# A change to a kernel

A Trainium2 kernel in raw Bass. Each change is traced through the code before it is run; then its result is given, and at the end why.

## The inputs

From the reference program:

~~~python
D_MODEL = 1024
BATCH = 1
SEQ = 256
DEPTH = 2
GRID_W = 64
CTX_LEN = 256
N_EVEN = (DEPTH + 1) // 2
N_ODD = DEPTH // 2
MIX_WIDTH = D_MODEL
DA_HEADS = 4
DA_DK = 64
DA_DV = 2 * DA_DK
MLA_HEADS = 4
MLA_NOPE = 128
MLA_ROPE = 64
MLA_V = 128
MLA_Q_LORA = 256
MLA_KV_LORA = 128
EV_IN = 3 * DA_HEADS * 2 * DA_DK + MLA_Q_LORA + MLA_KV_LORA + MLA_ROPE
NA_HEADS = 16
NA_DH = 64
NA_KH = 8
NA_KW = 16
D_FF = -(-8 * D_MODEL // (3 * 256)) * 256
ROPE_THETA = 10000.0
Q_BLOCK = 128
EPS = 1e-6
NEG_INF = -1e30
CHUNK = 64
PE_DIM = 256
M_HEADS = 4
M_DK = 256
M_DV = 256
M_QK = M_HEADS * M_DK
M_V = M_HEADS * M_DV
CONV_K = 4
R_HEADS = 4
R_DK = 256
R_DV = 512
R_QK = R_HEADS * R_DK
R_V = R_HEADS * R_DV
ROPE_BASE = 10000.0
D_FF_2 = 4 * D_MODEL
IN_SIZES = (M_QK, M_QK, M_V, M_V, M_HEADS, M_HEADS, R_QK, R_QK, R_V, R_V, D_MODEL, D_MODEL)
N_IN = M_QK * 2 + M_V * 2 + M_HEADS * 2 + R_QK * 2 + R_V * 2 + D_MODEL * 2
F_GATE_OFFSET = M_QK * 2 + M_V * 2 + M_HEADS
def setup_inputs(seed=0):
    out = dict(first_inputs(seed))
    for name, value in second_inputs(seed + 1).items():
        if name != "x":
            out[name + "_2"] = value
    return out
def setup_inputs(seed=0):
    import zlib
    import numpy as np
    out = dict(_drawn_inputs(seed))
    spreads = {}
    factors = {'da_q_g': 5.784,
     'da_k_g': 5.042,
     'da_lq1': 200.0,
     'da_lk1': 3.212,
     'da_lq2': 3.305,
     'mla_q_a_g': 8.0,
     'mla_kv_a_g': 5.48,
     'mla_q_g': 8.0,
     'mla_k_g': 8.0,
     'mla_kr_g': 8.0,
     'na_q_g': 8.0,
     'na_k_g': 8.0,
     'na_rpb': 5.832,
     'conv_b_2': 8.0,
     'm_norm_g_2': 3.234,
     'r_norm_g_2': 3.182,
     'b_ff2_2': 3.392,
     'norm3_g_2': 21.02,
     'b_ff1_2': 3.148}
    for name, (base, spread) in spreads.items():
        noise = np.random.default_rng([zlib.crc32(name.encode()), seed]).standard_normal(out[name].shape)
        drawn = base * np.exp(spread * noise) if base else spread * noise
        out[name] = __import__('jax').numpy.asarray(drawn.astype(out[name].dtype))
    for name, factor in factors.items():
        out[name] = (out[name] * factor).astype(out[name].dtype)
    return out
~~~

## The kernel

This version passes the check below. Parts that the changes do not touch are left out, as marked.

~~~python
import itertools
from contextlib import ExitStack
import numpy as np
import concourse.bass as bass
from concourse import mybir
ALU = mybir.AluOpType
ACT = mybir.ActivationFunctionType
F32 = mybir.dt.float32
F32R = mybir.dt.float32r
AX_X = mybir.AxisListType.X
P = 128
D = 1024
KD = D // P
SEQ = 256
# ... lines 15 to 21 left out
NA_ROWS = SEQ // GRID_W
# ... lines 23 to 26 left out
R_H = 4
# ... lines 28 to 41 left out
EARLY_TABS = 264
RING = 4
# ... lines 44 to 55 stand in the diff
        out[name] = (at, at + n)
        at += n
    return out, at
def tables():
    s, n = spans(TABS)
    t = np.zeros((P, n), np.float32)
    def put(name, a):
        t[:a.shape[0], s[name][0]:s[name][1]] = a.reshape(a.shape[0], -1)
# ... lines 64 to 75 left out
    put("cosT", np.cos(ang2))
    put("sinT", np.sin(ang2))
    p = np.arange(P)
    s_of = np.concatenate([np.zeros(256), np.full(128, 128)])[None, :] + p[:, None]
    t_of = np.concatenate([np.arange(256), np.arange(128, 256)])[None, :] + 0 * p[:, None]
    lg = np.log(1.0 - np.exp2(-5.0 - np.arange(R_H)))
# ... lines 82 to 88 stand in the diff
        self.sem, self.name, self.plan, self.count = sem, name, plan, 0
    def now(self, *step, by=1):
        self.count += by
        self.plan[(self.name, step)] = self.count
        return self.sem, by
    def after(self, *step):
        return self.sem, self.plan.get((self.name, step), 1)
    def alias(self, *step):
        self.plan[(self.name, step)] = self.count
# ... lines 98 to 103 left out
        for _ in range(2 if m < 3 else 1):
# ... lines 105 to 115 left out
def attention_units(v):
# ... lines 117 to 136 left out
    for pair in range(NA_H // 2):
        for t in range(TX):
# ... lines 139 to 141 left out
            na.append(dict(scores=[([a[r, pair, q] for a in v["nqT"]], [a[r, pair, :] for a in v["nkT"]]) for r in rows],
                           bias=v["rel"][pair // 4][:, t, 2 * (pair % 4):2 * (pair % 4) + 2, :], rows=rows,
                           value=[[v["nv"][:, j, h] for j in range(4)] for h in heads], out=(pair, q)))
# ... lines 145 to 151 stand in the diff
            return ctx.enter_context(nc.sbuf_tensor(name, shape, F32))
        def ev(name):
            return Event(ctx.enter_context(nc.semaphore(name)), name, plan)
# ... lines 155 to 161 left out
        def place(name, n, dt=F32, at=None):
            start = cursor[0] if at is None else at
            if at is None:
                cursor[0] += -(-n // 8) * 8
            assert cursor[0] <= arena_floats, name
            return nc.alloc_sbuf_tensor_at(name, [P, n], dt, offset=base + 4 * start), start
# ... lines 168 to 177 stand in the diff
        xnr_, _ = place("xn_r", 4 * D, F32R, xn_at)
        G, g_at = place("G", 4096)
        G_r, _ = place("G_r", 4096, F32R, g_at)
        SCR, scr_at = place("SCR", 2048)
        SCR_r, _ = place("SCR_r", 2048, F32R, scr_at)
        colt = place("colt", ncols)[0]
        rowt = place("rowt", nrows)[0]
# ... lines 185 to 192 stand in the diff
        modc = [bias_[:, l * 96:l * 96 + 96].rearrange("p (k c) -> p k c", c=2) for l in range(2)]
        mod_bias = bias_[:, 192:288].rearrange("p (l k) -> p l k", l=2)
        stat = place("stat", 216)[0]
        small = place("small", 64)[0]
        bgate = place("bgate", 4)[0][0:4, :].rearrange("p (l g) -> p l g", l=2)
        n_big = 12288
        BIG, big_at = place("BIG", n_big)
        BIGR, _ = place("BIGR", n_big, F32R, big_at)
# ... lines 201 to 203 left out
        PS = ctx.enter_context(nc.psum_tensor("PS", [P, 8, 512], F32))
# ... lines 205 to 208 left out
        def tab(name, parts=P):
            return tabt[0:parts, ts[name][0]:ts[name][1]]
# ... lines 211 to 213 left out
        hT = {4: pair_of((xhi_, xlo_), 512, KD), 2: pair_of((xhi_, xlo_), 256, KD)}
# ... lines 215 to 219 left out
        rstd_col = [stat[:, 8 + t:9 + t] for t in range(2)]
# ... lines 221 to 253 left out
        cond = bias_[:, 544:544 + KD * COND_W].rearrange("p (k c) -> p k c", c=COND_W)
        yT_na = pair_of((xhi_[:, 0:2048], xhi_[:, 2048:4096]), 256, 8)
# ... lines 256 to 265 stand in the diff
        hr = [free_a[:, 2048:4096], free_b[:, 2048:4096]]
        ymT = pair_of((bigr(4096, 2048), bigr(6144, 2048)), 256, 8)
# ... lines 268 to 274 stand in the diff
        pw = big(9216, 2048).rearrange("p (k t) -> p k t", k=KD)
        pe_gate = SCR[:, 0:1024].rearrange("p (b s t) -> p b s t", b=2, s=2)
# ... lines 277 to 283 left out
        shifted, pT_ready, wgate_ready = ev("shifted"), ev("pT_ready"), ev("wgate_ready")
        out_done = ev("out_done")
        vec_chain, act_chain = ev("vec_chain"), ev("act_chain")
        projected = ev("projected")
        stored = ev("stored")
# ... lines 289 to 302 left out
        scored, max_ready, exp_ready, probs_ready = ev("scored"), ev("max_ready"), ev("exp_ready"), ev("probs_ready")
        probs_turned, probsT_ready, attended, y_out = ev("probs_turned"), ev("probsT_ready"), ev("attended"), ev("y_out")
        y_ready = ev("y_ready")
        unit_acted, qk_ready, qk_ready_act = ev("unit_acted"), ev("qk_ready"), ev("qk_ready_act")
# ... lines 307 to 313 stand in the diff
            return modc[l][:, kind * 8 + k, who:who + 1]
        def copy_plan():
            plan_ = {}
            def add(key, nb, tiles, dst, width=P, kind="plain"):
                plan_[key] = (nb, tiles, width, dst, kind)
# ... lines 319 to 362 left out
        def _(pe):
            reader = {}
            state = {"c": 0, "b": 0, "m": 0, "unturned": None}
            split = []
            def claim(*banks):
                for b in banks:
                    if b in reader:
                        pe.wait_ge(*reader.pop(b))
            def take_raw(st, l):
# ... lines 372 to 374 left out
                pe.wait_ge(*w_in[c % RING].after(c))
# ... lines 376 to 386 left out
            def ends(mm, c, st, l, j, g=0):
                mm.then_inc(*projected.now(st, l, j, g))
                plan[("last chunk", st, l, j)] = c
            def product(o, lhs, rhs, start, stop, group=False):
                more = dict(skip_group_check=True) if group else {}
                pe.matmul(o, lhs[0], rhs[0], start=start, stop=False, **more)
                pe.matmul(o, lhs[0], rhs[1], start=False, stop=False, **more)
                return pe.matmul(o, lhs[1], rhs[0], start=False, stop=stop, **more)
# ... lines 395 to 525 left out
            def root_of_parts(key):
                acc, _, sq = sums[2]
# ... lines 528 to 584 left out
            def attend(at_start, at_step):
# ... lines 586 to 597 left out
                def turn_probs(ph, u):
                    _, b, _, slot = attention_banks(ph, u)
# ... lines 600 to 607 left out
                def values(ph, u):
# ... lines 609 to 613 left out
                    for j in range(n):
                        pT_, val = probT[ph][:, u % 2, j * P:(j + 1) * P], d["value"][j]
# ... lines 616 to 684 left out
            def mod_chunk():
# ... lines 686 to 694 left out
                first = i == 0 and kg == 0
# ... lines 696 to 833 left out
            def scores_pair(l, kind, h, qkT):
                b = 4 if kind == "m" else 4 + h % 2
                claim(b)
                for s in range(2):
                    cols = slice(0, 256) if s == 0 else slice(256, 384)
                    for j in range(2):
                        mm = pe.matmul(PS[:, b, cols], qkT[:, 8 + 2 * h + j, s * P:(s + 1) * P],
# ... lines 841 to 851 stand in the diff
                claim(6, 7)
# ... lines 853 to 864 stand in the diff
                lhs = tokens(hT[2])
                for j in range(4):
                    if j == 0:
                        project_feat("mqk", l, 1, hT[2], freed=evicted("mqk", l), side=0, need=copied(("n1", l)), deep=[0])
                        project_tok("mv", l, 1, KD, lhs, biased=True, side=1, deep=[0])
                        sum_of_squares(("n1", l), 2, True)
                    project_feat("mqk", l, 1, hT[2], freed=evicted("mqk", l), n0=j, side=0, need=None if j else copied(("n1", l)),
                                 deep=None if j else [1])
                    if j == 0:
# ... lines 874 to 884 stand in the diff
                        pe.wait_ge(*gate_scan.after(l))
                        claim(5)
                        for i in range(2):
                            for t in range(2):
                                mm = pe.transpose(PS[:, 5, (2 * i + t) * 4:(2 * i + t) * 4 + 4],
                                                  gt[:, 4 * i, t * P:(t + 1) * P], ident[0:4, 0:4])
                        mm.then_inc(*gate_turned.now(l))
                        reader[5] = gate_cols.after(l)
                    project_tok("mv" if j < 2 else "mo", l, 1, KD, lhs, n0=j % 2, biased=True, side=1,
                                deep=None if j else [1])
                project_feat("rqk", l, 4, hT[2], freed=evicted("rqk", l))
                pe.wait_ge(*qk_ready_act.after("m", l, 3))
                for h in range(R_H):
# ... lines 898 to 906 stand in the diff
                    turn(("ym", l), 4, 2, lambda b, t: hm[t][:, b * P:(b + 1) * P],
                         ready=lambda t: y_ready.after("ym", l), b0=4 * g)
                for h in range(R_H):
                    scores_pair(l, "r", h, rqkT)
# ... lines 911 to 919 stand in the diff
                def turn_mg(g):
                    turn(("mg", l), 4, 2, lambda b, t: merged[:, t, b * P:(b + 1) * P],
                         ready=lambda t: stored.after("w_br", l, g, 0), b0=4 * g)
                project_tok("w_bm", l, 2, KD, tokens(ymT), need=copied(("ym", l)), between=at_steps({2: lambda: turn_yr(0)}))
                turn_yr(1)
                project_tok("w_br", l, 2, 16, tokens(yrT), need=copied(("yr", l), 16),
# ... lines 926 to 929 left out
                for part in range(2):
# ... lines 931 to 933 left out
                    for nb in range(2):
                        for kg in range(4):
# ... lines 936 to 938 left out
                            for s in range(4):
# ... lines 940 to 946 left out
                                if part == 1 and kg == 3 and at:
                                    mm.then_inc(*projected.now("ff2", l, nb, s // 2))
# ... lines 949 to 951 left out
                            else:
                                mm.then_inc(*projected.now(("chunk", c)))
# ... lines 954 to 956 left out
                for b in range(4):
# ... lines 958 to 963 left out
                    mm.then_inc(*projected.now("w_pe", l, 0, b))
# ... lines 965 to 973 left out
        def _(sp):
            def first(st, l):
                return plan.get(("first chunk", st, l), -9)
            sp.dma_start(colt[:, :], cols_d).then_inc(*cols_in.now(by=16))
            sp.dma_start(ring[:, 0, :], chunks_d[0]).then_inc(*w_in[0].now(0, by=16))
            sp.dma_start(tabt[:, 0:EARLY_TABS], tabs_d[:, 0:EARLY_TABS]).then_inc(*ident_in.now(by=16))
            sp.dma_start(mod_bias, modb_d).then_inc(*modb_in.now(by=16))
            for c in range(1, n_chunks):
                if c == 2:
                    sp.dma_start(X[:, 0, :, :], x_d).then_inc(*x_in.now(by=16))
                    sp.dma_start(X[:, 1, :, :], ctx_d).then_inc(*x_in.now(by=16))
                if c == 2 * len(MOD_PARTS[0][0]) + 3:
                    sp.dma_start(tabt[:, EARLY_TABS:], tabs_d[:, EARLY_TABS:]).then_inc(*tab_in.now(by=16))
                    sp.dma_start(rowt[:, :], rows_d.partition_broadcast(P)).then_inc(*tab_in.now(by=16))
                    sp.dma_start(wgate[:, :], wgate_d).then_inc(*wgate_in.now(by=16))
                    sp.dma_start(bgate[:, :, :], bgate_d).then_inc(*wgate_in.now(by=16))
                if c >= RING:
                    sp.wait_ge(*projected.after("used", c - RING))
                for part in range(2):
                    if c == first("w_out", 1) + 1 + part:
                        sp.wait_ge(*(projected.after("od_kv", 1, 3, 1) if part else turned.after("nak", 7)))
                        heads = slice(part * 8, part * 8 + 8)
                        for t in range(TX):
                            for half in range(2):
                                row0 = NA_KH - 1 - (2 * t + half)
                                src = rel_d[:, heads, row0:row0 + NA_ROWS, :].rearrange("q h i c -> q h (i c)")
                                sp.dma_start(v["rel"][part][64 * half:64 * half + 64, t], src
                                             ).then_inc(*rel_in[part].now(by=16))
                for l in range(2):
                    if c == first("mqk", l) + RING:
                        sp.wait_ge(*(x_ready.after("ffn_out", 1, 1, 1) if l == 0 else x_ready.after("pe_g", 0, 1, 1)))
# ... lines 1005 to 1010 stand in the diff
                    if b == 0:
                        sp.wait_ge(*x_ready.after("ffn_out", 1, 1, 1))
                    if b >= 2:
                        sp.wait_ge(*stored.after("bias", b - 2))
                    sp.dma_start(bias_ring[:, b % 2, :], brows_d[b:b + 1, :].partition_broadcast(P)
                                 ).then_inc(*bias_in[b % 2].now(b, by=16))
            for part in range(4):
                sp.wait_ge(*normed.after("out", 2 * part + 1))
                sp.dma_start(out[:, 512 * part:512 * part + 512], xn_[:, 512 * part:512 * part + 512]
                             ).then_inc(*out_done.now(by=16))
            sp.wait_ge(out_done.sem, out_done.count)
        @block.scalar
        def _(act):
            def link(ins, e=act_chain, *key):
                ins.then_inc(*e.now(*key))
                act.wait_ge(e.sem, e.count)
# ... lines 1027 to 1029 left out
            def split_to(last):
                while state["split"] < min(last + 1, len(chunks)):
# ... lines 1032 to 1034 left out
                    act.wait_ge(*w_in[n % RING].after(n))
                    if i >= HI_RING:
                        act.wait_ge(*projected.after("used", chunks[i - HI_RING]))
                    act.activation(w_hi[:, i % HI_RING, :], ring[:, n % RING, :], ACT.Copy).then_inc(*hi_ready.now(n))
# ... lines 1039 to 1044 left out
            def copy_turned(key, b0=0, nb=None):
                blocks, tiles, width, dst, kind = copies[key]
                for b in range(b0, b0 + (nb or blocks)):
                    src = PS[:, turn_bank(key, b), 0:tiles * P]
                    if kind in ("plain", "one"):
                        if b % 2 or kind == "one":
                            act.wait_ge(*turned.after(key, b))
                            act.activation(dst(b), src, ACT.Copy).then_inc(*copied_s.now(key, b))
                    elif kind == "parts":
                        act.wait_ge(*turned.after(key, b))
                        act.activation(dst(b)[0], src, ACT.Copy).then_inc(*copied_s.now(key, b))
            def square(key, tiles, k):
                acc, _, sq = sums[tiles]
                if k >= 3:
                    act.wait_ge(*x_summed.after(key, k - 2))
                dst = sq[k % 2] if k else acc
# ... lines 1061 to 1087 left out
            def norm_mod(key, tiles, part, middle=None):
                l, kind = key[1], 0 if key[0] == "mix" else 3
                act.wait_ge(*mods_ready.after(l, part))
                def high(k):
                    act.wait_ge(*full_ready.after(key, k))
                    act.activation(hT[tiles][0][:, k, :], full[tiles][:, k, :], ACT.Copy).then_inc(*copied_s.now(key, k))
# ... lines 1094 to 1109 left out
            def attend(at_start, at_step):
                probT = {ph: probsT[ph].rearrange("p (b k) -> p b k", b=2) for ph in ("da", "mla")}
                def exps(ph, u):
                    d = units[ph][u]
                    s, _, _, slot = attention_banks(ph, u)
                    top, total, _ = stat_cols(ph, u)
                    act.wait_ge(*max_ready.after(ph, u))
                    for i in range(len(d["scores"])):
                        ins = act.activation(probs[ph][:, slot, i, 0:d["nk"]], PS[:, s + i, 0:d["nk"]], ACT.Exp,
                                             bias=stat[:, top + i:top + i + 1],
# ... lines 1120 to 1135 left out
            def attend_pairs():
                us = units["na"]
                probT = probsT["na"].rearrange("p (b i k) -> p b i k", b=2, i=2)
                def exps(u):
                    s = pair_banks(u)[0]
                    for i in range(2):
# ... lines 1142 to 1145 left out
                        act.activation(probs["na"][:, u % 2, i, :], PS[:, s + i, :], ACT.Exp,
                                       bias=stat[:, 192 + k:193 + k],
# ... lines 1148 to 1279 left out
            first = place_of[plan["first chunk", "w_out", 0]]
# ... lines 1281 to 1320 left out
            for k in range(KD):
                act.wait_ge(*scaled.after(("ffn", 1), k))
                act.activation(hT[2][0][:, k, :], full[2][:, k, :], ACT.Identity,
                               bias=modc[1][:, 24 + k, 0:1]).then_inc(*copied_s.now(("ffn", 1), k))
# ... lines 1325 to 1332 left out
            for l in range(2):
# ... lines 1334 to 1339 left out
                for j in range(4):
# ... lines 1341 to 1345 left out
                    for s in range(4):
                        at = 1024 * (j % 2) + 256 * s
                        ins = act.activation(conv_in[:, s, 3:259], SCR[:, at:at + 256], ACT.Identity,
                                             bias=col("b_mqk")[:, l * 16 + j * 4 + s:l * 16 + j * 4 + s + 1])
                    link(ins, unit_acted, "mqk", l, j, 0)
                    for s in range(4):
                        ch = j * 4 + s
                        ins = act.activation(mqkT[:, ch, :], conv_in[:, s, 0:256], ACT.Identity,
                                             bias=col("conv_b")[:, l * 16 + ch:l * 16 + ch + 1],
# ... lines 1355 to 1369 left out
                for j in range(4):
                    split_to(place_of[plan["last chunk", "rqk", l, j]] + AHEAD + (j < 3))
                    act.wait_ge(*scaled.after("rqk", l, j))
                    for s in range(4):
                        ins = act.activation(rope_in[:, s, :], rope_in[:, s, :], ACT.Identity,
                                             bias=col("b_rqk")[:, l * 16 + j * 4 + s:l * 16 + j * 4 + s + 1])
# ... lines 1376 to 1417 left out
                for j in range(8):
# ... lines 1419 to 1423 left out
                    for s in range(4):
                        o = SCR[:, 1024 * pair + 256 * s:1024 * pair + 256 * s + 256]
                        ins = act.activation(o, o, ACT.Identity,
                                             bias=col("b_ff1")[:, l * 32 + j * 4 + s:l * 32 + j * 4 + s + 1])
# ... lines 1428 to 1449 left out
        def _(dve):
            def link(ins, e=vec_chain, *key):
                ins.then_inc(*e.now(*key))
                dve.wait_ge(e.sem, e.count)
# ... lines 1454 to 1467 left out
            def copy_turned(key, b0=0, nb=None):
                blocks, tiles, width, dst, kind = copies[key]
                for b in range(b0, b0 + (nb or blocks)):
                    src = PS[:, turn_bank(key, b), 0:tiles * P]
# ... lines 1472 to 1479 left out
            def split(pair, src):
                link(dve.tensor_copy(pair[0], src))
                return dve.tensor_tensor(pair[1], src, pair[0].bitcast(F32), ALU.subtract)
            def add_square(key, tiles, k):
                acc, _, sq = sums[tiles]
# ... lines 1485 to 1554 left out
            def rms_sums(key, x4, sq, by_act=False):
                _, t, g, d = x4.shape
# ... lines 1557 to 1564 left out
            def rms_scale(key, x4, gains):
                _, t, g, d = x4.shape
# ... lines 1567 to 1592 left out
            def attend(at_start, at_step):
# ... lines 1594 to 1600 left out
                def norms(ph, u):
                    if ph == "mla":
                        return
                    _, o, r = stat_cols(ph, u)
# ... lines 1605 to 1612 left out
                def outs(ph, u):
                    d, b = units[ph][u], attention_banks(ph, u)[2]
                    _, o, r = stat_cols(ph, u)
# ... lines 1616 to 1643 left out
                        ins = dve.tensor_tensor_reduce(near, near, us[u]["bias"][:, i, :], 1.0, stat[:, k + i:k + i + 1], ALU.add, ALU.max,
                                                       stat[:, k + i:k + i + 1])
# ... lines 1646 to 1674 left out
            def modulation(l, part):
# ... lines 1676 to 1681 left out
                for j0 in runs:
                    n = next(i for i in range(1, 13) if j0 + i not in js)
                    m = modc[l][:, 4 * j0:4 * (j0 + n), :]
                    bias = mod_bias[:, l, 4 * j0:4 * (j0 + n)].unsqueeze(2).to_broadcast([P, 4 * n, 2])
# ... lines 1686 to 1737 left out
            def store(st, l, n, groups, dst, n0=0):
                for j in range(n0, n0 + n):
                    if st != "ev_in":
                        lo_for(st, l, j)
                    for g in range(groups):
                        pair = (j * groups + g) % 2
                        o = dst(j, g)
                        dve.wait_ge(*projected.after(st, l, j, g))
                        dve.tensor_copy(o, pair_view(pair)[:, :, 0:o.shape[2]]).then_inc(*stored.now(st, l, j, g))
            def swiglu(l, tiles, key):
# ... lines 1748 to 1750 left out
                for part, n in enumerate(FF_PARTS[l]):
                    for j in range(n0, n0 + n):
# ... lines 1753 to 1757 left out
                        for i in range(1 if l else 2):
# ... lines 1759 to 1762 left out
                            if l:
                                up = SCR[:, 1024 + unit % 2 * 512:1536 + unit % 2 * 512]
                                for a, o in ((0, s), (1, up)):
# ... lines 1766 to 1769 left out
                                    ins.then_inc(*stored.now("ffn_in", 1, j, a))
                                dve.wait_ge(stored.sem, stored.count)
# ... lines 1772 to 1778 left out
                            dve.wait_ge(*projected.after("ffn_in", l, j, u))
# ... lines 1780 to 1801 left out
            ev = place_of[plan["first chunk", "ev_in", 0]]
            norm_mod(("mix", 0), 4, KD, (0, 0), None, lambda: lo_to(ev))
# ... lines 1804 to 1810 stand in the diff
                 lam_logit)
            def ev_store(j):
# ... lines 1813 to 1820 left out
            dve.wait_ge(stored.sem, stored.count)
# ... lines 1822 to 1902 left out
            dve.wait_ge(stored.sem, stored.count)
# ... lines 1904 to 1922 left out
            def biased(st, l, n, dst, n0=0, side=None):
                for j in range(n0, n0 + n):
                    b = state["b"]
                    state["b"] += 1
                    lo_for(st, l, j)
                    dve.wait_ge(*projected.after(st, l, j, 0))
# ... lines 1929 to 1936 stand in the diff
                link(dve.memset(small[:, 16:17], 0.0), sums_ready, "hm", l)
                dve.wait_ge(*root_ready.after("hm", l))
                link(dve.reciprocal(stat[:, 152:160], stat[:, 144:152]))
                for t in range(2):
                    for h in range(R_H):
                        i = t * R_H + h
# ... lines 1943 to 1950 left out
                dve.wait_ge(*tok_acted.after("mo", l, 1, 0))
# ... lines 1952 to 1976 left out
            def merge_m(l, j):
                dve.wait_ge(*projected.after("w_bm", l, j, 0))
# ... lines 1979 to 1981 left out
                dve.tensor_tensor(merged[:, :, cols], pair_view(j), gm[:, :, cols],
                                  ALU.mult).then_inc(*stored.now("w_bm", l, j, 0))
            def wide(buf):
                return lambda j: buf[:, :, j * 512:(j + 1) * 512]
            for l in range(2):
                lo_to(place_of[plan["first chunk", "mqk", l]] + 3)
                inverse_root(("n1", l), 2, True)
                rstd = sums[2][1]
                def scale(st, j, bank, o):
                    lo_for(st, l, j)
                    dve.wait_ge(*projected.after(st, l, j, 1))
                    dve.tensor_tensor(o, PS[:, bank:bank + 2, :].rearrange("p b (s t) -> p (b s) t", s=2),
                                      bc(rstd, [P, 4, 256]), ALU.mult).then_inc(*scaled.now(st, l, j))
# ... lines 1995 to 1999 left out
                for j in range(4):
                    conv_scale(j)
                    lo_to(place_of[plan["last chunk", "mqk", l, j]] + AHEAD + 1)
# ... lines 2003 to 2009 stand in the diff
                        link(ins)
                        link(dve.scalar_tensor_tensor(gt[:, 2, :], gt[:, 1, :], -1.0, gt[:, 1, :], ALU.mult, ALU.max), gate_abs, l)
                    dve.wait_ge(*tap_ready.after(l, j))
                    for k in range(1, 4):
# ... lines 2014 to 2017 left out
                            ins = dve.scalar_tensor_tensor(o, conv_ins[j % 2][:, s, k:k + 256], wk, o, ALU.mult, ALU.add)
# ... lines 2019 to 2025 stand in the diff
                        link(dve.scalar_tensor_tensor(gt[:, 1, :], gt[:, 1, :], 0.0, gt[:, 2, :], ALU.min, ALU.subtract))
                        link(dve.memset(gt[:, 4, :], 0.0))
                        link(dve.tensor_tensor_scan(gt[:, 2, :], gt[:, 1, :], gt[:, 4, :], 0.0, ALU.add, ALU.add))
                        link(dve.tensor_tensor(gt[:, 0, :], gt[:, 0, :], gt[:, 2, :], ALU.subtract))
# ... lines 2030 to 2036 stand in the diff
                for j in range(4):
                    scale("rqk", j, 2 * (j % 2), SCR[:, 0:1024].rearrange("p (s t) -> p s t", s=4))
                    if j < 3:
                        lo_to(place_of[plan["last chunk", "rqk", l, j]] + AHEAD + 1)
                    dve.wait_ge(*unit_acted.after("rqk", l, j, 0))
# ... lines 2042 to 2049 left out
                    ins.then_inc(*qk_ready.now("rqk", l, j, 0))
# ... lines 2051 to 2053 left out
                mask = tab("mask")
# ... lines 2055 to 2075 left out
                    link(ins, y_out, "r", l, h)
                def r_out(h):
# ... lines 2078 to 2092 stand in the diff
                    biased("rv", l, 1, wide(rv), h)
                    if h >= 1:
                        m_out(h - 1)
                biased("rg", l, 1, wide(rg))
                m_out(R_H - 1)
                norm_m(l)
                biased("rg", l, 3, wide(rg), 1)
                decay = tab("decay").rearrange("p (h n) -> p h n", h=R_H)
                for h in range(R_H):
                    dve.wait_ge(*scored.after("r", l, h))
# ... lines 2103 to 2133 left out
                for j in range(2):
# ... lines 2135 to 2140 left out
                    dve.wait_ge(*projected.after("w_br", l, j, 0))
# ... lines 2142 to 2147 left out
                def update(st, key, add):
                    dve.wait_ge(x_ready.sem, x_ready.count)
                    before = []
                    for j in range(2):
                        for i in range(2):
                            if i == 0:
                                lo_for(st, l, j)
                            dve.wait_ge(*projected.after(st, l, j, i))
# ... lines 2156 to 2231 left out
def lay_out(i):
# ... lines 2233 to 2293 left out
    wg = i["w_in_2"][:, :, 4096:4104].reshape(2, KD, P, 8).transpose(2, 0, 1, 3).reshape(P, -1)
# ... lines 2295 to 2302 left out
def kernel(**inputs):
    import concourse.bacc as bacc
    from concourse.bass_utils import run_bass_kernel_spmd
    arrays = lay_out({k: np.asarray(a) for k, a in inputs.items()})
    plan = {}
# ... lines 2308 to 2314 stand in the diff
~~~

## The check

Each version is built for the chip and then run in the instruction-level simulator with its race detector on. The run must end, and the outputs must be finite and agree with the reference within bounds. A version can fail by a data race, a semaphore race, a deadlock, NaN or inf, wrong values, a read of memory that it has not written, or a refusal by the build. The simulator fills memory that was never written with NaN and refuses most reads of bytes that still belong to an earlier tile.

## Change 1, to the kernel above

~~~diff
--- before.py
+++ after.py
@@ -44,12 +44,15 @@
 HI_RING = 3
 AHEAD = HI_RING - 1
 REL_W = 2 * GRID_W - 1
+MV_W = 256 + 1
+X_HALF = 4096 + 2 * R_H
+GATE_COLS = 2 * KD * 4 * R_H
 COLS = [("cond", 2 * KD), ("mix_g", 2 * KD), ("ffn_g", 2 * KD), ("n1", 2 * KD), ("n2", 2 * KD), ("n3", 2 * KD),
         ("b_mqk", 32), ("b_rqk", 32), ("conv_w", 128), ("conv_b", 32), ("b_ff1", 64), ("b_ff2", 2 * KD), ("fin_g", KD)]
 ROWS = [("da_q_g", 64), ("da_k_g", 64), ("lq", 128), ("lk", 128), ("da_out_g", 128), ("mla_q_a_g", 256),
         ("mla_kv_a_g", 128), ("mla_q_g", 192), ("mla_k_g", 128), ("mla_kr_g", 64), ("na_q_g", 64), ("na_k_g", 64)]
 TABS = [("ident", 128), ("sel_c", 2 * PACK), ("ones", 128), ("cos", 64), ("sin", 64), ("cosT", 256), ("sinT", 256),
-        ("decay", 4 * 384), ("mask", 384), ("sel_h", 4 * 128)]
+        ("decay", 4 * 384), ("mask", 384)]
 def spans(items):
     at, out = 0, {}
     for name, n in items:
@@ -82,7 +85,6 @@
     put("decay", np.stack([np.where(t_of >= s_of, np.exp((t_of - s_of) * g), 0.0) for g in lg], 1))
     put("mask", np.where(t_of >= s_of, 0.0, NEG))
     put("ones", np.ones((P, P)))
-    put("sel_h", np.repeat(np.eye(R_H)[:, :, None], P, 2))
     return t
 class Event:
     def __init__(self, sem, name, plan):
@@ -145,7 +147,7 @@
     phases["da"], phases["mla"], phases["na"] = da, mla, na
     return phases
 def build_program(nc, plan, ins, out):
-    x_d, ctx_d, chunks_d, cols_d, rows_d, tabs_d, modb_d, rel_d, brows_d, bgate_d, wgate_d, nrows_d, pT_d = ins
+    x_d, ctx_d, chunks_d, cols_d, rows_d, tabs_d, modb_d, rel_d, brows_d, bgate_d, wgate_d, nrows_d, pT_d, u_d = ins
     ctx = ExitStack()
     with ctx:
         def sb(name, shape):
@@ -168,10 +170,11 @@
         raw_, raw_at = place("raw", RING * CHUNK)
         wlo_, _ = place("w_lo", RING * CHUNK, F32R, raw_at)
         whi_, _ = place("w_hi", HI_RING * CHUNK, F32R)
-        xboth_, xhi_at = place("x_hi_lo", 8192, F32R)
-        xhi_, xlo_, xlo_at = xboth_[:, 0:4096], xboth_[:, 4096:8192], xhi_at + 4096
+        xboth_, xhi_at = place("x_hi_lo", 2 * X_HALF, F32R)
+        xhi_, xlo_, xlo_at = xboth_[:, 0:4096], xboth_[:, X_HALF:X_HALF + 4096], xhi_at + X_HALF
         free_a, _ = place("free_a", 4096, F32, xhi_at)
         free_b, _ = place("free_b", 4096, F32, xlo_at)
+        mv_, _ = place("mv", 2 * R_H * MV_W, F32, xhi_at + 2048)
         X_ = place("X", 4 * D)[0]
         X = X_[:, :].rearrange("p (w k t) -> p w k t", w=2, k=KD)
         xn_, xn_at = place("xn", 4 * D)
@@ -185,8 +188,8 @@
         gt = rowt[0:4, 0:1280].rearrange("p (a t) -> p a t", a=5)
         tabt = place("tabt", ntabs)[0]
         wgate = place("wgate", 128)[0]
-        wgh = place("wgate_hi", 128, F32R)[0]
-        wgl = place("wgate_lo", 128, F32R)[0]
+        wg_ = place("wgate_hi_lo", GATE_COLS + 32, F32R)[0]
+        wg = wg_[:, 0:GATE_COLS].rearrange("p (l h g k c) -> p l h g k c", l=2, h=2, g=2, k=KD)
         pT = place("pT", 512)[0]
         bias_ = place("bias_ring", 2 * NC_)[0]
         bias_ring = bias_[:, :].rearrange("p (b n) -> p b n", b=2)
@@ -256,10 +259,11 @@
         units = attention_units(v)
         mqkT = big(0, 4096).rearrange("p (c t) -> p c t", c=16)
         rg = big(0, 4096).rearrange("p (t c) -> p t c", t=2)
+        u_rows = xn_[:, 2048:3072].rearrange("p (h t) -> p h t", h=R_H)
         conv_ins = [big(4096 + 1040 * i, 1036).rearrange("p (s t) -> p s t", s=4) for i in range(2)]
         rqkT = big(4096, 4096).rearrange("p (c t) -> p c t", c=16)
         rv = big(8192, 4096).rearrange("p (t c) -> p t c", t=2)
-        mv = free_a[:, 2048:4096].rearrange("p (t c) -> p t c", t=2)
+        mv = mv_[:, :].rearrange("p (t h c) -> p t h c", t=2, h=R_H)
         mo = free_b[:, 2048:4096].rearrange("p (t c) -> p t c", t=2)
         gm, gr = X_[:, 2048:4096].rearrange("p (t d) -> p t d", t=2), xn[:, 2:4, :]
         hm = [xn[:, t, :] for t in range(2)]
@@ -268,7 +272,7 @@
         yrT = pair_of((bigr(0, 4096), bigr(8192, 4096)), 256, 16)
         merged = SCR[:, :].rearrange("p (t c) -> p t c", t=2)
         ffT = {l: pair_of((bigr(0, k * n), bigr(k * n, k * n)), n, k) for l, n, k in ((0, 512, 8), (1, 256, 22))}
-        x_both = xboth_[:, :].rearrange("p (h k t) -> p h k t", h=2, t=256)[:, :, 0:KD, :]
+        x_both = xboth_[:, :].rearrange("p (h n) -> p h n", h=2)[:, :, 0:KD * 256].rearrange("p h (k t) -> p h k t", t=256)
         ff_both = bigr(0, 44 * 256).rearrange("p (h k t) -> p h k t", h=2, t=256)
         ff2T = pair_of((bigr(0, 4096), bigr(4096, 4096)), 256, 16)
         pT2 = (bigr(8192, 512), bigr(8704, 512))
@@ -307,7 +311,7 @@
         ff_acted, tap_ready = ev("ff_acted"), ev("tap_ready")
         gate_abs, gate_act, gate_scan, gate_turned, gate_cols = (ev("gate_abs"), ev("gate_act"), ev("gate_scan"),
                                                                 ev("gate_turned"), ev("gate_cols"))
-        u_bc, exp_arg = ev("u_bc"), ev("exp_arg")
+        u_out, u_bc, exp_arg = ev("u_out"), ev("u_bc"), ev("exp_arg")
         tok_acted, shift_ready = ev("tok_acted"), ev("shift_ready")
         hidden = ev("hidden")
         def gate(l, kind, k, who):
@@ -841,11 +845,10 @@
                                        qkT[:, 2 * h + j, s * P:256], start=j == 0, stop=j == 1)
                 mm.then_inc(*scored.now(kind, l, h))
                 reader[b] = probs_ready.after(kind, l, h)
-                if kind == "m":
-                    claim(5)
-                    pe.matmul(PS[:, 5, 0:256], tab("sel_h", 4)[:, h * P:(h + 1) * P], gt[:, 3, :],
-                              start=True, stop=True).then_inc(*u_bc.now(l, h))
-                    reader[5] = exp_arg.after(l, h)
+            def mv_of(s, h):
+                return mv[:, s, h, :]
+            def rv_of(s, h):
+                return rv[:, s, h * 512:(h + 1) * 512]
             def values_pair(l, kind, h, val, dv):
                 pe.wait_ge(*probs_ready.after(kind, l, h))
                 pb = SCR[:, 384 * (h % 2):384 * (h % 2) + 384]
@@ -853,12 +856,7 @@
                 for t in range(2):
                     blocks = [pb[:, 0:128]] if t == 0 else [pb[:, 128:256], pb[:, 256:384]]
                     for s, lhs in enumerate(blocks):
-                        mm = pe.matmul(PS[:, 6 + t, 0:dv], lhs, val[:, s, h * dv:(h + 1) * dv],
-                                       start=s == 0, stop=s == len(blocks) - 1)
-                    if kind == "m":
-                        for s, lhs in enumerate(blocks):
-                            mm = pe.matmul(PS[:, 6 + t, 256:257], lhs, small[:, 60:61],
-                                           start=s == 0, stop=s == len(blocks) - 1)
+                        mm = pe.matmul(PS[:, 6 + t, 0:dv], lhs, val(s, h), start=s == 0, stop=s == len(blocks) - 1)
                 mm.then_inc(*attended.now(kind, l, h))
                 reader[6] = reader[7] = y_out.after(kind, l, h)
             for l in range(2):
@@ -874,11 +872,11 @@
                         if l == 0:
                             pe.wait_ge(*wgate_ready.after())
                         claim(4)
-                        for gate in range(2):
-                            for kt in range(KD):
-                                at = (l * KD + kt) * 8 + 4 * gate
-                                mm = product(PS[0:4, 4, gate * 256:gate * 256 + 256], (wgh[:, at:at + 4], wgl[:, at:at + 4]),
-                                             [a[:, kt, :] for a in hT[2]], kt == 0, kt == KD - 1)
+                        for kt in range(KD):
+                            at = l * 4 * KD * R_H + kt * R_H
+                            lanes = wg_[:, at:at + P]
+                            mm = pe.matmul(PS[:, 4, :].rearrange("p (h t) -> p h t", h=2), lanes, x_both[:, :, kt, :],
+                                           start=kt == 0, stop=kt == KD - 1)
                         mm.then_inc(*projected.now("gates", l, 0, 0))
                         reader[4] = gate_abs.after(l)
                     if j == 3:
@@ -898,9 +896,9 @@
                     scores_pair(l, "m", h, mqkT)
                     project_tok("rv", l, 1, KD, lhs, n0=h, biased=True)
                     if h >= 1:
-                        values_pair(l, "m", h - 1, mv, 256)
+                        values_pair(l, "m", h - 1, mv_of, MV_W)
                 project_tok("rg", l, 1, KD, lhs, biased=True)
-                values_pair(l, "m", R_H - 1, mv, 256)
+                values_pair(l, "m", R_H - 1, mv_of, MV_W)
                 project_tok("rg", l, 3, KD, lhs, n0=1, biased=True)
                 pe.wait_ge(*qk_ready.after("rqk", l, 3, 0))
                 def turn_ym(g):
@@ -911,9 +909,9 @@
                     project_tok("gm" if h < 2 else "gr", l, 1, KD, lhs, n0=h % 2, biased=True,
                                 between=at_steps({0: lambda: turn_ym(0)}) if h == 3 else None)
                     if h >= 1:
-                        values_pair(l, "r", h - 1, rv, 512)
+                        values_pair(l, "r", h - 1, rv_of, 512)
                 turn_ym(1)
-                values_pair(l, "r", R_H - 1, rv, 512)
+                values_pair(l, "r", R_H - 1, rv_of, 512)
                 def turn_yr(g):
                     turn(("yr", l), 4, 2, lambda b, t: hr[t][:, b * P:(b + 1) * P],
                          ready=lambda t: y_ready.after("yr", l, g // 2), b0=4 * g)
@@ -1005,6 +1003,15 @@
                         sp.dma_start(G[:, 0:3072], nrows_d[l:l + 1, :].partition_broadcast(P)
                                      ).then_inc(*nrows_in.now(l, by=16))
                         sp.dma_start(pT[:, :], pT_d[:, l, :]).then_inc(*pT_in.now(l, by=16))
+                for l in range(2):
+                    if c == first("rqk", l) + RING:
+                        sp.wait_ge(*gate_scan.after(l))
+                        if l:
+                            sp.wait_ge(*stored.after("w_br", 0, 1, 0))
+                        sp.dma_start(u_d, gt[:, 3, :]).then_inc(*u_out.now(l, by=16))
+                    if c == first("rqk", l) + RING + 1:
+                        sp.wait_ge(*u_out.after(l))
+                        sp.dma_start(u_rows, u_d.rearrange("h t -> (h t)").partition_broadcast(P)).then_inc(*u_bc.now(l, by=16))
                 sp.dma_start(ring[:, c % RING, :], chunks_d[c]).then_inc(*w_in[c % RING].now(c, by=16))
                 if ("bias", c - 2) in plan:
                     b = plan[("bias", c - 2)]
@@ -1804,7 +1811,11 @@
             lo_to(ev + 1)
             dve.wait_ge(*tab_in.after())
             dve.wait_ge(*wgate_in.after())
-            split((wgh[:, :], wgl[:, :]), wgate[:, :]).then_inc(*wgate_ready.now())
+            dve.memset(wg_[:, GATE_COLS:GATE_COLS + 32].bitcast(F32), 0.0)
+            for l in range(2):
+                wg_in = wgate[:, 64 * l:64 * l + 64].rearrange("p (k g c) -> p g k c", k=KD, g=2)
+                ins = split((wg[:, l, 0], wg[:, l, 1]), wg_in)
+            ins.then_inc(*wgate_ready.now())
             lam_product = stat[:, 0:128]
             link(dve.tensor_tensor(lam_product, row("lq"), row("lk"), ALU.mult))
             link(dve.tensor_reduce(small[:, 18:20], lam_product.rearrange("p (a d) -> p a d", a=2), AX_X, ALU.add),
@@ -1929,8 +1940,10 @@
                     dve.wait_ge(*bias_in[b % 2].after(b))
                     o = dst(j)
                     for t in range(2):
-                        ins = dve.scalar_tensor_tensor(o[:, t, :], PS[:, 2 * (j % 2 if side is None else side) + t, :], rstd_col[t],
-                                                       bias_ring[:, b % 2, :], ALU.mult, ALU.add)
+                        src, bias = PS[:, 2 * (j % 2 if side is None else side) + t, :], bias_ring[:, b % 2, :]
+                        if st == "mv":
+                            src, bias = (a.rearrange("p (h c) -> p h c", h=2) for a in (src, bias))
+                        ins = dve.scalar_tensor_tensor(o[:, t], src, rstd_col[t], bias, ALU.mult, ALU.add)
                     ins.then_inc(*stored.now(st, l, j, 0))
                     stored.alias("bias", b)
             def norm_m(l):
@@ -2003,7 +2016,15 @@
                     if j == 0:
                         dve.wait_ge(*projected.after("gates", l, 0, 0))
                         for i in range(2):
-                            ins = dve.tensor_tensor(gt[:, i, :], PS[0:4, 4, 256 * i:256 * i + 256], rstd[0:4, :], ALU.mult)
+                            ins = dve.tensor_copy(gt[:, i, :], PS[32 * i:32 * i + 4, 4, 0:256])
+                        link(ins)
+                        for lane, at in ((0, 256), (64, 0)):
+                            for i in range(2):
+                                ins = dve.tensor_tensor(gt[:, i, :], gt[:, i, :], PS[lane + 32 * i:lane + 32 * i + 4, 4, at:at + 256],
+                                                        ALU.add)
+                            link(ins)
+                        for i in range(2):
+                            ins = dve.tensor_tensor(gt[:, i, :], gt[:, i, :], rstd[0:4, :], ALU.mult)
                         link(ins)
                         for i in range(2):
                             ins = dve.tensor_scalar(gt[:, i, :], gt[:, i, :], bgate[:, l, i:i + 1], None, ALU.add)
@@ -2019,7 +2040,7 @@
                         if k < 3:
                             link(ins)
                     ins.then_inc(*qk_ready.now("mqk", l, j, 0))
-                    st, dst = ("mv", mv) if j < 2 else ("mo", mo)
+                    st, dst = ("mv", lambda j: mv[:, :, 2 * j:2 * j + 2, 0:256]) if j < 2 else ("mo", wide(mo))
                     if j == 1:
                         lo_for(st, l, 1)
                         dve.wait_ge(*gate_act.after(l))
@@ -2030,7 +2051,10 @@
                         link(dve.tensor_tensor_scan(gt[:, 4, :], gt[:, 0, :], gt[:, 0, :], 0.0, ALU.max, ALU.max))
                         link(dve.tensor_scalar(gt[:, 3, :], gt[:, 4, :], -1.0, None, ALU.mult))
                         link(dve.tensor_tensor(gt[:, 4, :], gt[:, 4, :], gt[:, 2, :], ALU.add), gate_scan, l)
-                    biased(st, l, 1, wide(dst), j % 2, 1)
+                    if j == 0:
+                        dve.wait_ge(*projected.after("mv", l, 0, 0))
+                        dve.memset(mv[:, :, :, 256:257], 1.0)
+                    biased(st, l, 1, dst, j % 2, 1)
                 cosT, sinT = (bc(tab(n), [P, 2, 256]) for n in ("cosT", "sinT"))
                 rope_in = SCR[:, 0:1024].rearrange("p (h s t) -> p h s t", h=2, s=2)
                 tmp = SCR[:, 1024:2048].rearrange("p (a h t) -> p a h t", a=2, h=2)
@@ -2078,15 +2102,16 @@
                     r_copy(h)
                     head_stats("hr", h, hr, 512)
                 def arg(h):
-                    dve.wait_ge(*u_bc.after(l, h))
+                    dve.wait_ge(*u_bc.after(l))
                     e = SCR[:, 768 + 384 * (h % 2):1152 + 384 * (h % 2)]
-                    ub = PS[:, 5, 0:256]
+                    ub = u_rows[:, h, :]
                     dve.scalar_tensor_tensor(e[:, 0:256], ub, small[:, 24 + h:25 + h], mask[:, 0:256], ALU.add, ALU.add)
                     link(dve.scalar_tensor_tensor(e[:, 256:384], ub[:, 128:256], small[:, 28 + h:29 + h],
                                                   mask[:, 256:384], ALU.add, ALU.add), exp_arg, l, h)
                 for h in range(R_H):
                     arg(h)
                     dve.wait_ge(*exp_ready.after("m", l, h))
+                    dve.wait_ge(*scored.after("m", l, h))
                     link(dve.scalar_tensor_tensor(SCR[:, 384 * (h % 2):384 * (h % 2) + 384], PS[:, 4, 0:384],
                                                   QK_SCALE, SCR[:, 768 + 384 * (h % 2):1152 + 384 * (h % 2)],
                                                   ALU.mult, ALU.mult), probs_ready, "m", l, h)
@@ -2308,7 +2333,8 @@
     for _ in range(2):
         nc = bacc.Bacc("TRN2", target_bir_lowering=False, num_devices=1, dynamic_dma_scratch_size=2048)
         ins = [nc.dram_tensor(n + "_in", a.shape, F32, kind="ExternalInput").ap() for n, a in zip(NAMES, arrays)]
+        u_d = nc.dram_tensor("u_rows", (R_H, SEQ), F32, kind="Internal").ap()
         out = nc.dram_tensor("out", (P, KD * SEQ), F32, kind="ExternalOutput").ap()
-        build_program(nc, plan, ins, out)
+        build_program(nc, plan, [*ins, u_d], out)
     r = run_bass_kernel_spmd(nc, [{n + "_in": a for n, a in zip(NAMES, arrays)}], core_ids=[0])
     return np.ascontiguousarray(r.results[0]["out"].reshape(P, KD, SEQ).transpose(2, 1, 0)).reshape(1, SEQ, D)
~~~

### Trace

1. Hunks in order.
   - Constants: MV_W=257, X_HALF=4104, GATE_COLS=256. `sel_h` is dropped (512 floats).
   - `u_d` joins `ins`.
   - `x_hi_lo` becomes 8208 floats, with a new alias `mv` at `xhi_at + 2048`.
   - `wg_` (288 floats, F32R) replaces two tensors of 128.
   - `u_rows` is a view of `xn_[:, 2048:3072]`, and `mv` is reshaped to (t, h, 257).
   - `x_both` is re-cut, and event `u_out` is added.
   - PE: the u matmul into bank 5 and the separate ones-column matmul go. The gates become one 8-step matmul into bank 4.
   - SP: two DMAs per layer pass through `u_d`.
   - DVE: the weight split, `biased`, the gate sum, a ones memset, `arg`, and a new wait on `scored`.
   - Host: an Internal DRAM tensor.

2. Space: `x_hi_lo` grows by 16 floats and `wg_` by 32, while the tables shrink by 512. The arena need falls, so this closes.

3. Overlap of `mv`. It has 2*4*257 = 2056 floats and runs from xhi+2048 to xhi+4104. `xlo_at` is xhi+4104, so it ends exactly where the lo half begins. hT[2] hi holds xhi+0..2047, so the projections still read untouched bytes. `hr[0]` shares the region but belongs to the r phase. Its product follows all the m products on PE, whose MATMULs complete in program order.

4. `x_both`: 8208 splits into 2 × 4104, the first 2048 of each being cut as (8,256). Hi starts at 0 and lo at 4104, matching `xlo_`. This closes.

5. Gate weights. For l=0, kt=3, `at` is 12 and lane m reads column 12+m. Lane 0 is h=0,g=0,k=3; lane 32 is g=1; lane 64 is h=1,g=0; lane 96 is h=1,g=1. The other lanes take other k columns and are not read. The largest read is l=1, kt=7: 156..283, below 288. Columns 256..287 are written by `dve.memset(wg_[:, GATE_COLS:GATE_COLS + 32].bitcast(F32), 0.0)`. For l=0 the lanes run into l=1's columns, and `wgate_ready` is signalled only after l=1's split, last in DVE's FIFO. No unwritten column is read. The source view `(k g c) -> p g k c` agrees with the old index `(l*KD+kt)*8 + 4*gate`. Whether the builder objects to a zero written as F32 under an F32R operand is not shown; the Trainium skill does not say.

6. Gate product. Output `[128, 2, 256]` is 512 fp32, one bank. The start flag at kt=0 covers all four quadrants, which are all written. DVE then adds lane 32i cols 0:256 (hi·hi), the same lane cols 256:512 (w hi·x lo), and lane 64+32i cols 0:256 (w lo·x hi). These are the three terms of `product`. Are the operands legal? Each add has one PSUM and one SBUF input. The Trainium skill's VectorE page ties its hang to two SBUF tensor inputs starting in different quadrants, so it does not arise. Read-after-write on `gt` is separated by `link(ins)` after each pair. All bank 4 reads precede `gate_abs`, which is `reader[4]`. This closes.

7. Values of v. `biased("mv")` with j=0 writes heads 0,1 and with j=1 heads 2,3, columns 0:256; source and bias are both [P,2,256]. `mo` keeps `wide(mo)`. The ones column is written by `dve.memset(mv[:, :, :, 256:257], 1.0)` for all t and h, before any `probs_ready` of m. `values_pair` then multiplies 257 columns into `PS[:, 6+t, 0:257]`, so the normaliser lands in column 256 as before.

8. Can the memset's wait deadlock? `dve.wait_ge(*projected.after("mv", l, 0, 0))` now comes before `lo_for` inside `biased`. PE's order is mqk0 part 0, mv0 part 0, mqk0 part 1, mv0 part 1. DVE has already run `lo_to(place_of[plan["last chunk", "mqk", l, j]] + AHEAD + 1)`, three chunks past the last of mqk0. With one chunk per part that is two past mv0's last; with two per part it is one past. The low halves mv0 needs are therefore made before the wait. PE's gates need only hT[2], the weights and bank 4. No cycle appears.

9. SP ordering. At c = first rqk + 4, SP has already waited for the first rqk chunk to be used. PE reaches that chunk only after `pe.wait_ge(*gate_scan.after(l))` at j=3, so waiting for `gate_scan` cannot block the ring. The write to `u_d` reads `gt[:, 3, :]`, set before `gate_scan`. The second DMA is issued after `sp.wait_ge(*u_out.after(l))`, a full 16. The Trainium skill's DMA page requires exactly that completion wait between dependent DMAs.

10. Layer 1: rewriting `u_d` must follow layer 0's broadcast read. SP waits for `stored.after("w_br", 0, 1, 0)`, a DVE event later than `dve.wait_ge(*u_bc.after(l))` of layer 0. That also orders the increments of `u_out` and `u_bc`, 16 then 32. Layer 1's DVE write to `gt[:, 3]` likewise follows layer 0's `u_bc`. The sync block is traced before DVE, so `u_bc.after(l)` finds its count.

11. Shapes: the destination is [128,4,256] and the source [128,1024]. The counts agree at 1024 per partition. Whether `dma_start` insists on equal rank is not printed; the row-bias load pairs `bias_ring[:, b % 2, :]` with a broadcast of `brows_d[b:b+1, :]`.

12. Who else uses xn 2048:3072 while `u_rows` lives there? `hm` takes 0:2048. `gr` takes 2048:4096 and is stored by `biased` on DVE after every `arg`. Earlier normalisation readers feed the projections that precede `gate_scan`. The place of `sums[2][1]`, still read by the rqk scaling, is in left-out lines; nothing printed puts it there.

13. Waits that went with the removed u matmul. `u_bc.after(l, h)` used to imply the scores of head h were complete before DVE read `PS[:, 4, 0:384]`. The added `dve.wait_ge(*scored.after("m", l, h))` restores that. Bank 5 keeps `reader[5] = gate_cols.after(l)` for the r scores. `arg(0)` can now write SCR 768:1152 earlier. Its former users are the rope buffers, whose ACT work DVE has awaited through `unit_acted`. At h=2 the probability slot is rewritten after `m_out(0)`, run in trip 1. This closes.

14. Weighing: each traced change closes. The riskiest new access is the DRAM round trip into `u_rows`, closed by `sp.wait_ge(*u_out.after(l))`, the `stored` wait and `u_bc`. What remains is unseen use of xn and builder rules on the DMA shapes and the F32R zeroes. The forecast is a pass.

Verdict before the run: it passes the check (chance of passing: 77 in 100).

### Result

The version passed the check. It also gave the right result on a Trainium2 chip.

## Why change 1 passed

A near version failed with a data race:

~~~text
PsumBankConflict: PSUM bank conflict (core 0): DVE READ(PS) and the earlier PE WRITE(PS) both use PSUM bank 4, partitions 0-31, and nothing orders them: the earlier instruction is PE instruction #5973 and engine DVE is only synchronized with PE instructions through #5969.
Prior Instruction I-6909 :  PE Matmult out=[dt.float32@PS_set+2304:[[4096, 128], [1, 128]]] in=[dt.float32@BIG_73_set+384:[[12288, 128], [1, 128]], dt.float32@BIG_73_set+2432:[[12288, 128], [1, 128]]] start_tensor_calc=False stop_tensor_calc=True tile_size=(128, 128) tile_position=(0, 0)  update:S[scored]++1
[cut]
~~~

From that version to this one:

~~~diff
--- before.py
+++ after.py
@@ -2112,4 +2112,5 @@
                     arg(h)
                     dve.wait_ge(*exp_ready.after("m", l, h))
+                    dve.wait_ge(*scored.after("m", l, h))
                     link(dve.scalar_tensor_tensor(SCR[:, 384 * (h % 2):384 * (h % 2) + 384], PS[:, 4, 0:384],
                                                   QK_SCALE, SCR[:, 768 + 384 * (h % 2):1152 + 384 * (h % 2)],
~~~

The fragile place is the DVE read of `PS[:, 4, 0:384]` for the m heads. In the kernel before the change, PE wrote head h's scores to bank 4, then issued the `sel_h` matmul into bank 5, which raised `u_bc`. `arg(h)` waited for that event. The Trainium skill's TensorE page says that MATMULs complete in program order, so the same wait also covered the scores.

The change takes u from a DMA, and `dve.wait_ge(*u_bc.after(l))` now says nothing about PE's scores. `exp_ready` likely adds nothing either, since the exponent's argument comes from `u_rows`, the `small` columns and `mask`; ACT's lines for it are left out. The added `dve.wait_ge(*scored.after("m", l, h))` supplies the missing order.

The near version differs only by that line. Its message names PE's write at PS+2304, which is bank 4, column 256: the second score block, with `S[scored]++1`, against a DVE read. The operands at BIG+384 and BIG+2432 are `mqkT` channels 1 and 9, so the head is 0. DVE was synchronized with PE only through #5969, while the writer is #5973.

The deciding rule is the PSUM page's: two engines on one bank and quadrant must be ordered. The message reports the same conflict. The near version on a chip: not run.

The trace in hindsight. The forecast was right. Step 13 decided it: it named the order that went with the removed matmul, "`u_bc.after(l, h)` used to imply the scores of head h were complete", and the added line that restores it. The near version's message confirms that step. The pass settles the open builder doubts of steps 5 and 11, and shows no conflict over `u_rows` in xn, step 12's doubt about `sums[2][1]`. Step 8 rested on left-out chunk splitting and `lo_to`, step 10 on the left-out `w_br` merge, step 12 on left-out stores and readers of xn, and step 13 on the left-out `m_out`.

To carry over. When a change moves one product off an engine and its event goes to a DMA, list every other write which the old event covered through in-order matmul completion, and find a new wait for each PSUM read that relied on it.
